# Two hybrid attention layers, each followed by a routed mixture of experts

A Trainium2 kernel in raw Bass, and a series of changes to it. Each change is traced through the code, then its result is given.

The kernel runs two layers over 256 tokens of width 1024; each layer is a 16-head attention mixer followed by a grouped top-two mixture of 32 experts. The sync engine streams the projection and expert weights through a ring of 16 buffers, the tensor engine multiplies into PSUM banks, and the scalar and vector engines evacuate and transform the results. Experts run in 8 batches of 4 with 32 token slots each: one-hot matrices gather tokens, and a weighted matrix scatters the outputs back into `x`. A main round always runs, and seven extra rounds run when some expert has more than 32 tokens; otherwise an `Else` adds the skipped semaphore counts. Explicit semaphores, two `Signals` sets among them, order the accesses across engines and, the tensor engine's own matmuls and transposes apart, within them.

## The inputs

The reference program's inputs, by name, type and shape:

~~~text
x: float32 [1, 256, 1024]
mix_norm: float32 [2, 1024]
ffn_norm: float32 [2, 1024]
ab_w_in: float32 [1, 1024, 2304]
a_q_norm: float32 [1, 64]
a_k_norm: float32 [1, 64]
b_q_norm: float32 [1, 64]
b_k_norm: float32 [1, 64]
b_sink: float32 [1, 8]
ab_w_out: float32 [1, 1024, 1024]
c_w_in: float32 [1, 1024, 1536]
c_q_norm: float32 [1, 64]
c_k_norm: float32 [1, 64]
c_w_out: float32 [1, 1024, 1024]
moe_group_w: float32 [2, 1024, 4]
moe_group_b: float32 [2, 4]
moe_expert_w: float32 [2, 4, 1024, 8]
moe_expert_b: float32 [2, 4, 8]
moe_w_gate: float32 [2, 4, 8, 1024, 256]
moe_w_up: float32 [2, 4, 8, 1024, 256]
moe_w_down: float32 [2, 4, 8, 256, 1024]
~~~

## The kernel

This version passes the check below. Parts that the changes do not touch are left out, as marked.

~~~python
from contextlib import ExitStack
import numpy as np
import concourse.bass as bass
from concourse import mybir
ALU = mybir.AluOpType
ACT = mybir.ActivationFunctionType
F32 = mybir.dt.float32
I32 = mybir.dt.int32
AX = mybir.AxisListType.X
P = 128
D = 1024
SEQ = 256
NT = SEQ // P
NC = D // P
HD = 64
HEADS = 16
A_HEADS = B_HEADS = 8
GRID_W = 64
EPS = 1e-6
GROUPS, PER_GROUP = 4, 8
EXPERTS = GROUPS * PER_GROUP
DFF = 256
NR = GROUPS + EXPERTS
SLOTS = 32
ROUNDS = SEQ // SLOTS
BATCH = 4
BATCHES = EXPERTS // BATCH
HALF = 512
FAR = 1e30
UNIT = 2048
RING = 16
STAGE = BATCH
PER_BATCH = 3 * STAGE
PER_ROUND = 3 * EXPERTS
LOOP = 4
SLABS = (9, 6)
OUTS = 4
C_IDENT = 0
C_TRI = C_IDENT + P
C_ONES = C_TRI + P
C_IOTA = C_ONES + P
C_REV4 = C_IOTA + P
C_REV32 = C_REV4 + GROUPS
C_BASE = C_REV32 + EXPERTS
C_DIST = C_BASE + EXPERTS
C_MA = C_DIST + NT * SEQ
C_MB = C_MA + NT * SEQ
C_KEEP = C_MB + NT * SEQ
C_COS = C_KEEP
C_SIN = C_COS + NT * HD
C_ALL = C_SIN + NT * HD
# ... lines 52 to 79 left out
def slope(i):
    return float(np.float32(2.0 ** (-8.0 * (i + 1) / HEADS)))
def first_unit(layer, part):
    at = 0 if layer == 0 else SLABS[0] + OUTS + PER_ROUND
    return at + {"in": 0, "out": SLABS[layer], "experts": SLABS[layer] + OUTS}[part]
def hybrid_moe_kernel(nc, x_d, mix_norm, ffn_norm, ab_w_in, a_q_norm, a_k_norm, b_q_norm, b_k_norm, b_sink,
                      ab_w_out, c_w_in, c_q_norm, c_k_norm, c_w_out, moe_group_w, moe_group_b, moe_expert_w,
                      moe_expert_b, moe_w_gate, moe_w_up, moe_w_down, cst_d, out_d):
    with ExitStack() as ctx:
        def sb(name, shape, dt=F32):
            return ctx.enter_context(nc.sbuf_tensor(name, shape, dt))
        def sem(name):
            return ctx.enter_context(nc.semaphore(name))
# ... lines 93 to 110 left out
        rstd = sb("rstd", [P, NT])
        newton = sb("newton", [P, 2, NT * 4])
        head_ss = sb("head_ss", [P, NT * 4])
        head_rs = sb("head_rs", [P, NT * 4])
        negmax = sb("negmax", [P, 2, NT])
        rowsum = sb("rowsum", [P, 2, NT])
        rowinv = sb("rowinv", [P, 2, NT])
        sink_e = sb("sink_e", [P, 2, NT])
        logit = sb("logit", [P, NT, NR])
        r_g = sb("r_g", [P, 6, NT, GROUPS])
        r_s = sb("r_s", [P, 12, NT])
        rank = sb("rank", [P, 2, NT])
        first_slot = sb("first_slot", [P, 2, NT])
# ... lines 124 to 128 left out
        banks = ctx.enter_context(nc.psum_tensor("banks", [P, 8, HALF], F32))
        HT_TILES = 20
        headsT = area[:, 0:HT_TILES * SEQ].rearrange("p (n t) -> p n t", t=SEQ)
        KEYS = 8
        VW = 640
# ... lines 134 to 149 left out
        def work3(i):
            return work[:, 2 * i * HALF:2 * (i + 1) * HALF]
# ... lines 152 to 162 left out
        def bank(i):
            return banks[:, i, :]
        def bank2(i, a):
            return banks[:, i, :].rearrange("p (a b) -> p a b", a=a)
        Y_MIX = [[6, 7], [0, 1]]
        Y_MOE = [[4, 5], [6, 7]]
# ... lines 169 to 220 left out
                self.hiddenT = sem(name + "_hiddenT_ready")
                self.out_ps = sem(name + "_first_half_in_psum")
                self.out_a = sem(name + "_outputs_by_act")
                self.out_v = sem(name + "_outputs_by_dve")
                self.y_ps = sem(name + "_sums_in_psum")
                self.added = sem(name + "_sums_added")
        main, extra = Signals("main"), Signals("extra")
        s_done = sem("output_stored")
        def loaded(n):
            return 16 * (n // RING + 1)
        class Round:
            def __init__(self, sig, layer, first_batch, unit0, turns):
                self.sig, self.layer, self.first = sig, layer, first_batch
                self.unit0, self.turns = unit0, turns
            def batches_before(self, step, place):
                return self.first + (LOOP * step + place)
# ... lines 237 to 244 left out
        PER_SLOTS = 6
        def residual_ready(eng, m):
            if m == 0:
                eng.wait_ge(s_x, 16 * NT)
            elif m % 2:
                eng.wait_ge(s_x0, NT * (m + 1) // 2)
            else:
                eng.wait_ge(main.added, BATCHES * m // 2)
                eng.wait_ge(extra.added, (ROUNDS - 1) * BATCHES * m // 2)
        def over_batches(eng, body):
            with eng.Fori(0, BATCHES // LOOP) as step:
                for place in range(LOOP):
                    body(step, place)
        def all_rounds(eng, layer, one_round, counts, after=None):
            one_round(Round(main, layer, BATCHES * layer, first_unit(layer, "experts"), 0), 0)
            eng.wait_ge(s_most, layer + 1)
            most = eng.value_load(most_i[0:1, 0:1], min_val=0, max_val=SEQ)
            with eng.If(most > SLOTS):
                with eng.Fori(1, ROUNDS) as rnd:
                    before = (ROUNDS - 1) * layer - 1 + rnd
                    one_round(Round(extra, layer, before * BATCHES, 0, before * (PER_ROUND // RING)), rnd)
                if after:
                    after()
            with eng.Else():
                for s, per_round in counts:
                    eng.sem_inc(s, (ROUNDS - 1) * per_round)
        def head_place(layer, h):
            if layer == 1:
                return h // 2, KEYS + 2 * (h // 4) + h % 2, HD * (h // 4)
            if h < A_HEADS:
                return h // 2, KEYS + h, HD * h
            return h // 2, KEYS + A_HEADS + 2 * ((h - 8) // 4) + h % 2, 512 + HD * ((h - 8) // 4)
        SLAB_PLAN = [
# ... lines 278 to 282 left out
        TURNS = [[], []]
# ... lines 284 to 294 left out
        NORMED = [(lay, s) for lay in range(2) for s in range(SLABS[lay]) if SLAB_PLAN[lay][s][0] != "values"]
# ... lines 296 to 299 left out
            if SLAB_PLAN[layer][s][0] == "shared4":
                return normed[:, part, :].rearrange("p (t n) -> p t n", t=NT)
            return normed[:, k, :].rearrange("p (t n) -> p t n", t=NT)
        block = ctx.enter_context(nc.Block())
        @block.sync
        def _(sp):
            for t in range(NT):
                sp.dma_start(x[:, t, :], x_d[0, t * P:(t + 1) * P, :]).then_inc(s_x, 16)
            sp.dma_start(cst[:, C_IDENT:C_IDENT + P], cst_d[:, C_IDENT:C_IDENT + P]).then_inc(s_first, 16)
            for m in range(2):
                sp.dma_start(gains[:, m:4:2, :], (mix_norm, ffn_norm)[m].rearrange("l (p c) -> p l c", c=NC))\
                    .then_inc(s_first, 16)
            def room(n):
                if n >= RING:
                    sp.wait_ge(s_used, n - RING + 1)
            def load_in(layer, s):
                w_in = (ab_w_in, c_w_in)[layer][0].rearrange("(p c) n -> p c n", c=NC)
                n = first_unit(layer, "in") + s
                room(n)
                sp.dma_start(ring[n % RING][:, :].rearrange("p (c n) -> p c n", c=NC),
                             w_in[:, :, 256 * s:256 * s + 256]).then_inc(s_unit[n % RING], 16)
            def load_small():
                sp.dma_start(cst[:, P:C_KEEP], cst_d[:, P:C_KEEP]).then_inc(s_small, 16)
                sp.dma_start(raw_rope, cst_d[:, C_KEEP:C_ALL]).then_inc(s_small, 16)
                for c, g in enumerate((a_q_norm, a_k_norm, b_q_norm, b_k_norm)):
                    for r in range(2):
                        sp.dma_start(head_g[r * HD:(r + 1) * HD, c:c + 1], g[0].rearrange("(p c) -> p c", c=1))\
                            .then_inc(s_small, 16)
                sp.dma_start(gq_bc[:, :], c_q_norm[0].partition_broadcast(P)).then_inc(s_small, 16)
                sp.dma_start(gk_bc[:, :], c_k_norm[0].partition_broadcast(P)).then_inc(s_small, 16)
                sp.dma_start(sink[:, :], b_sink[0].partition_broadcast(P)).then_inc(s_small, 16)
                sp.dma_start(raw_gw, moe_group_w.rearrange("l (p c) g -> p l (c g)", c=NC)).then_inc(s_small, 16)
                for l in range(2):
                    sp.dma_start(raw_ew[:, l, :, :], moe_expert_w[l].rearrange("g (p c) e -> p g (c e)", c=NC))\
                        .then_inc(s_small, 16)
                    sp.dma_start(router_b[:, l, 0:GROUPS], moe_group_b[l].partition_broadcast(P)).then_inc(s_small, 16)
                    sp.dma_start(router_b[:, l, GROUPS:NR],
                                 moe_expert_b[l].rearrange("g e -> (g e)").partition_broadcast(P)).then_inc(s_small, 16)
            for layer in range(2):
# ... lines 339 to 343 left out
                for s in range(OUTS):
                    n = first_unit(layer, "out") + s
                    room(n)
                    sp.dma_start(ring[n % RING][:, :].rearrange("p (c n) -> p c n", c=2),
                                 w_out[256 * s:256 * s + 256, :].rearrange("(c p) n -> p c n", p=P))\
                        .then_inc(s_unit[n % RING], 16)
                gate = moe_w_gate[layer].rearrange("g e (p c) f -> (g e) p (c f)", c=NC)
                up = moe_w_up[layer].rearrange("g e (p c) f -> (g e) p (c f)", c=NC)
                down = moe_w_down[layer].rearrange("g e (c p) n -> (g e) p c n", p=P)
                def load_round(rd, rnd):
                    sig = rd.sig
                    if sig is extra:
                        sp.wait_ge(s_used, first_unit(layer, "experts") + PER_ROUND)
                        sp.wait_ge(sig.used, RING * rd.turns)
                    for b in range(BATCHES):
                        for stage, w in enumerate((gate, up, down)):
                            for j in range(STAGE):
                                k = rd.unit0 + PER_BATCH * b + STAGE * stage + j
                                if k >= RING:
                                    sp.wait_ge(sig.used, RING * rd.turns + k - RING + 1)
                                e = BATCH * b + j
                                if stage < 2:
                                    src, dst = w[e], ring[k % RING][:, :]
                                else:
                                    src, dst = w[e], ring[k % RING][:, :].rearrange("p (c n) -> p c n", c=2)
                                sp.dma_start(dst, src).then_inc(sig.unit[k % RING], 16)
                def last_used():
                    sp.wait_ge(extra.used, (ROUNDS - 1) * PER_ROUND * (layer + 1))
                all_rounds(sp, layer, load_round, [(u, 16 * PER_ROUND // RING) for u in extra.unit], last_used)
            sp.wait_ge(main.added, 2 * BATCHES)
            sp.wait_ge(extra.added, 2 * (ROUNDS - 1) * BATCHES)
            for t in range(NT):
                sp.dma_start(out_d[0, t * P:(t + 1) * P, :], x[:, t, :]).then_inc(s_done, 16)
            sp.wait_ge(s_done, 16 * NT)
        SMALL = 2 + 8 + 3 + 1 + 2 * 3
        @block.gpsimd
        def _(pool):
            n = [0]
            def link(ins):
                n[0] += 1
                ins.then_inc(s_pchain, 1)
                pool.wait_ge(s_pchain, n[0])
            pool.wait_ge(s_first, 48)
            pool.wait_ge(s_small, 16 * SMALL)
            for c in (0, 2):
                link(nc.gpsimd.tensor_scalar(head_g[:, c:c + 1], head_g[:, c:c + 1], -1.0, None, ALU.mult))
            for c in (1, 3):
                link(nc.gpsimd.tensor_scalar(head_g[:, c:c + 1], head_g[:, c:c + 1], 8.0, None, ALU.mult))
            nc.gpsimd.tensor_scalar(neg_sink[:, :], sink[:, :], -1.0, None, ALU.mult).then_inc(s_prep, 1)
            def table(h):
                if h >= 2:
                    pool.wait_ge(s_sc, 2 * (h - 1))
                mask = (C_MA, C_MB)[h // A_HEADS]
                i = 2 * h if h < A_HEADS else 2 * (h - A_HEADS) + 1
                b = bias[:, h % 2, :, :].rearrange("p t k -> p (t k)")
                link(nc.gpsimd.tensor_scalar(b, cst[:, C_DIST:C_DIST + HALF], slope(i), None, ALU.mult))
                nc.gpsimd.tensor_tensor(b, b, cst[:, mask:mask + HALF], ALU.add).then_inc(s_bias, 1)
            keys = area[:, KEYS * SEQ:HT_TILES * SEQ]
            nc.gpsimd.memset(keys, 0.0).then_inc(s_zero, 1)
            for h in range(2):
                table(h)
            for layer in range(2):
                nc.gpsimd.tensor_copy(router_w[:, layer, :, 0:GROUPS],
                                      raw_gw[:, layer, :].rearrange("p (c g) -> p c g", c=NC)).then_inc(s_prep, 1)
                for g in range(GROUPS):
                    a = GROUPS + g * PER_GROUP
                    nc.gpsimd.tensor_copy(router_w[:, layer, :, a:a + PER_GROUP],
                                          raw_ew[:, layer, g, :].rearrange("p (c e) -> p c e", c=NC))\
                        .then_inc(s_prep, 1)
            for i, (g, scale) in enumerate(((gq_bc, -1.0), (gk_bc, 8.0))):
                link(nc.gpsimd.tensor_scalar(g[:, :], g[:, :], scale, None, ALU.mult))
                for t in range(NT):
                    nc.gpsimd.tensor_tensor(rope[:, 2 * i, t, :], raw_rope[:, HD * t:HD * t + HD],
                                            g[:, :], ALU.mult).then_inc(s_prep, 1)
                    for b in range(2):
                        sin_v = raw_rope[:, HD * (NT + t):HD * (NT + t + 1)].rearrange("p (a b j) -> p a b j", a=2, b=2)
                        nc.gpsimd.tensor_tensor(
                            rope[:, 2 * i + 1, t, :].rearrange("p (a b j) -> p a b j", a=2, b=2)[:, :, b, :],
                            sin_v[:, :, b, :],
                            g[:, :].rearrange("p (a b j) -> p a b j", a=2, b=2)[:, :, 1 - b, :],
                            ALU.mult).then_inc(s_prep, 1)
            for h in range(2, HEADS):
                table(h)
            pool.wait_ge(s_tok, NT * 3)
            nc.gpsimd.memset(keys, 0.0).then_inc(s_zero, 1)
        PREP = 1 + 2 * (1 + GROUPS) + 2 * NT * 3
        @block.tensor
        def _(pe):
            def transpose_tokens(m):
                if m == 0:
                    pe.wait_ge(s_first, 48)
                for pair in range(NC // 2):
                    for c in range(2):
                        for t in range(NT):
                            if pair == 0 and c == 0:
                                pe.wait_ge(s_tok, NT * m + t + 1)
                            a = (c * NT + t) * P
                            ins = pe.transpose(bank(2 + pair)[:, a:a + P], tokens[:, t, 2 * pair + c, :], ident)
                    ins.then_inc(s_tokT_ps, 1)
            def tokT_ready(m):
                pe.wait_ge(s_tokT_a, 4 * (m + 1))
                pe.wait_ge(s_tokT_v, 2 * (m + 1))
# ... lines 446 to 509 left out
            def project_out(layer, u):
                n = first_unit(layer, "out") + u
                pe.wait_ge(s_att, HEADS // 2 * layer + 2 * u + 2)
                pe.wait_ge(s_unit[n % RING], loaded(n))
                w = ring[n % RING][:, :].rearrange("p (c n) -> p c n", c=2)
                for t in range(NT):
# ... lines 516 to 522 left out
            def router(layer):
                if layer == 0:
                    pe.wait_ge(s_prep, PREP)
                for t in range(NT):
                    for c in range(NC):
                        ins = pe.matmul(bank(6)[:, t * NR:(t + 1) * NR], tokT[:, c, t * P:(t + 1) * P],
                                        router_w[:, layer, c, :], start=(c == 0), stop=(c == NC - 1))
                ins.then_inc(s_rl_ps, 1)
                pe.wait_ge(s_pick, layer + 1)
                picked = r_e[:, 7, :, :]
                for t in range(NT):
                    pe.matmul(bank(1)[:, 0:EXPERTS], ones, picked[:, t, :], start=(t == 0), stop=(t == NT - 1))
                for t in range(NT):
                    o = bank(0)[:, t * EXPERTS:(t + 1) * EXPERTS]
                    for b in range(t):
                        pe.matmul(o, ones, picked[:, b, :], start=(b == 0), stop=False)
                    ins = pe.matmul(o, tri, picked[:, t, :], start=(t == 0), stop=True)
                ins.then_inc(s_pos_ps, 1)
            def experts(rd, rnd):
                sig, layer = rd.sig, rd.layer
                if sig is extra:
                    pe.wait_ge(main.added, BATCHES * (layer + 1))
                else:
                    pe.wait_ge(s_most, layer + 1)
                def batch(step, place):
                    g = rd.batches_before(step, place)
                    def arrived(stage):
                        for j in range(STAGE):
                            pe.wait_ge(sig.unit[rd.ring_slot(place, stage, j)], rd.unit_loaded(step, place, stage, j))
                    pe.wait_ge(sig.onehot, g + 1)
                    pe.wait_ge(sig.added, g)
                    for c in range(NC):
                        for t in range(NT):
                            ins = pe.matmul(bank(4 + c // 4)[:, c % 4 * P:(c % 4 + 1) * P], tokens[:, t, c, :],
                                            onehot[:, 0, t, :], start=(t == 0), stop=(t == NT - 1))
                        if c % 4 == 3:
                            ins.then_inc(sig.gather_ps, 1)
                    pe.wait_ge(sig.weighted, g + 1)
                    for t in range(NT):
                        ins = pe.transpose(bank(7)[:, t * P:(t + 1) * P], weighted[:, t, :], ident)
                    ins.then_inc(sig.scatter_ps, 1)
                    pe.wait_ge(sig.gather, 2 * (g + 1))
                    pe.wait_ge(sig.hidden, g)
                    for stage in range(2):
                        arrived(stage)
                        for c in range(NC):
                            for j in range(BATCH):
                                w = ring[rd.ring_slot(place, stage, j)][:, :].rearrange("p (c n) -> p c n", c=NC)
                                ins = pe.matmul(bank(stage)[j * SLOTS:(j + 1) * SLOTS, 0:DFF],
                                                gathered[:, 0, c, j * SLOTS:(j + 1) * SLOTS], w[:, c, :],
                                                start=(c == 0), stop=(c == NC - 1))
                        ins.then_inc(sig.used, STAGE)
                    pe.wait_ge(sig.hidden, g + 1)
                    for k in range(2):
                        ins = pe.transpose(bank(6)[:, k * P:(k + 1) * P], hidden[:, k * P:(k + 1) * P], ident)
                    ins.then_inc(sig.hiddenT_ps, 1)
                    pe.wait_ge(sig.hiddenT, g + 1)
                    pe.wait_ge(sig.out_a, g)
                    pe.wait_ge(sig.out_v, g)
                    arrived(2)
                    for half in range(2):
                        for k in range(2):
                            for j in range(BATCH):
                                w = ring[rd.ring_slot(place, 2, j)][:, :].rearrange("p (c n) -> p c n", c=2)
                                ins = pe.matmul(bank(2 + half)[j * SLOTS:(j + 1) * SLOTS, :],
                                                hiddenT[:, k, j * SLOTS:(j + 1) * SLOTS],
                                                w[:, k, half * HALF:(half + 1) * HALF],
                                                start=(k == 0), stop=(k == 1))
                        if half == 0:
                            ins.then_inc(sig.out_ps, 1)
                        else:
                            ins.then_inc(sig.used, STAGE)
                    pe.wait_ge(sig.scatter, g + 1)
                    for half in range(2):
                        pe.wait_ge((sig.out_a, sig.out_v)[half], g + 1)
                        for t in range(NT):
                            pe.matmul(bank(Y_MOE[t][half]), scatter[:, t * P:(t + 1) * P],
                                      outputs[:, half * HALF:(half + 1) * HALF],
                                      start=True, stop=True).then_inc(sig.y_ps, 1)
                over_batches(pe, batch)
            for layer in range(2):
                transpose_tokens(2 * layer)
                tokT_ready(2 * layer)
                for s in range(SLABS[layer] + 1):
                    if s < SLABS[layer]:
                        slab(layer, s)
                    if s >= 1:
# ... lines 610 to 616 left out
                        turn_prob(layer, h - 1)
                for u in range(OUTS):
                    project_out(layer, u)
                transpose_tokens(2 * layer + 1)
                tokT_ready(2 * layer + 1)
                router(layer)
                all_rounds(pe, layer, experts, [
                    (extra.used, PER_ROUND), (extra.gather_ps, 2 * BATCHES), (extra.scatter_ps, BATCHES),
                    (extra.hiddenT_ps, BATCHES), (extra.out_ps, BATCHES), (extra.y_ps, 4 * BATCHES)])
        @block.scalar
        def _(act):
            def square_sum(m):
                residual_ready(act, m)
                nc.scalar.activation(work3(0), x[:, 0, :], ACT.Square,
                                     accum_out=sumsq[:, 0:1]).then_inc(s_sq, 1)
            def take_tokT(m):
                if m == 0:
                    act.wait_ge(s_first, 48)
                for pair in (0, 2):
                    act.wait_ge(s_tokT_ps, 4 * m + pair + 1)
                    for c in range(2):
                        k = 2 * pair + c
                        nc.scalar.activation(tokT[:, k, :], bank2(2 + pair, 2)[:, c, :], ACT.Copy,
                                             scale=gains[:, m, k:k + 1]).then_inc(s_tokT_a, 1)
            def slab(layer, s):
                kind, col, _ = SLAB_PLAN[layer][s]
                act.wait_ge(s_used, first_unit(layer, "in") + s + 1)
                ps = bank2(s % 2, NT)
                if kind == "values":
# ... lines 646 to 651 left out
                if i >= 2:
                    act.wait_ge(s_slab, i - 1)
                nc.scalar.activation(square[:, i % 2, 0:NT * w].rearrange("p (t n) -> p t n", t=NT), ps[:, :, 0:w],
                                     ACT.Square).then_inc(s_sqh, 1)
            def take_heads(layer, s):
                i = turns_before(layer, s)
                for (ts, tile, g, part) in TURNS[layer]:
                    if ts != s:
                        continue
                    act.wait_ge(s_hT_ps, i + 1)
                    if i == 0:
                        act.wait_ge(s_prep, PREP)
                    scale = 1.0 if layer else head_g[:, g:g + 1]
                    ps = bank2(2 + i % 2, 2)
                    if tile < KEYS:
                        nc.scalar.activation(headsT[:, tile:tile + 2, :], ps, ACT.Copy, scale=scale).then_inc(s_hT, 1)
                    else:
                        act.wait_ge(s_zero, layer + 1)
                        for r in range(2):
                            rows = slice(r * HD, (r + 1) * HD)
# ... lines 672 to 675 left out
            def exponentials(layer, h):
                g = HEADS * layer + h
                act.wait_ge(s_sc, NT * (g + 1))
                if h >= 2:
                    act.wait_ge(s_pT_ps, g - 1)
                for t in range(NT):
                    src = score[:, h % 2, t, :] if layer == 0 else bank2(h % 2, NT)[:, t, :]
# ... lines 683 to 689 left out
            def take_probT(layer, h):
                g = HEADS * layer + h
                act.wait_ge(s_pT_ps, g + 1)
                act.wait_ge(s_pv_ps, HEADS // 2 * layer + h // 2)
                nc.scalar.activation(probT[:, h % 2, :, :], bank2(2 + h % 2, NT), ACT.Copy).then_inc(s_pT, 1)
            def take_att(layer, i):
                act.wait_ge(s_pv_ps, HEADS // 2 * layer + i + 1)
                nc.scalar.activation(attT[:, i, :], bank(4 + i % 2)[:, 0:SEQ], ACT.Copy).then_inc(s_att, 1)
            def router(layer):
                act.wait_ge(s_rd, 2 * layer + 1)
                nc.scalar.activation(r_g[:, 5, :, :], r_g[:, 4, :, :], ACT.Exp).then_inc(s_re, 1)
                act.wait_ge(s_rd, 2 * layer + 2)
                nc.scalar.activation(r_s[:, 6, :], r_s[:, 5, :], ACT.Exp).then_inc(s_re, 1)
            def experts(rd, rnd):
                sig = rd.sig
                def batch(step, place):
                    g = rd.batches_before(step, place)
                    act.wait_ge(sig.scatter_ps, g + 1)
                    nc.scalar.activation(scatter, bank(7)[:, 0:SEQ], ACT.Copy).then_inc(sig.scatter, 1)
                    act.wait_ge(sig.used, rd.units_used(step, place, 0))
                    act.wait_ge(sig.hidden, g)
                    nc.scalar.activation(silu, bank(0)[:, 0:DFF], ACT.Silu).then_inc(sig.silu, 1)
                    act.wait_ge(sig.hiddenT_ps, g + 1)
                    nc.scalar.activation(hiddenT, bank2(6, 4)[:, 0:2, :], ACT.Copy).then_inc(sig.hiddenT, 1)
                    act.wait_ge(sig.out_ps, g + 1)
                    nc.scalar.activation(outputs[:, 0:HALF], bank(2), ACT.Copy).then_inc(sig.out_a, 1)
                over_batches(act, batch)
            for layer in range(2):
                square_sum(2 * layer)
                take_tokT(2 * layer)
                for s in range(SLABS[layer] + 1):
                    if s < SLABS[layer]:
                        slab(layer, s)
                    if s >= 1:
# ... lines 724 to 728 left out
                        take_att(layer, (h - 3) // 2)
                    if 1 <= h <= HEADS:
                        take_probT(layer, h - 1)
                square_sum(2 * layer + 1)
                take_tokT(2 * layer + 1)
                router(layer)
                all_rounds(act, layer, experts, [
                    (extra.scatter, BATCHES), (extra.silu, BATCHES), (extra.hiddenT, BATCHES),
                    (extra.out_a, BATCHES)])
        @block.vector
        def _(dve):
            n = [0]
            V = nc.vector
            def link(ins):
                n[0] += 1
                ins.then_inc(s_dve, 1)
                dve.wait_ge(s_dve, n[0])
# ... lines 746 to 753 left out
            def normalise(m):
                residual_ready(dve, m)
                link(V.tensor_tensor_reduce(work3(1), x[:, 1, :], x[:, 1, :],
                                            1.0, 0.0, ALU.mult, ALU.add, sumsq[:, 1:2]))
                dve.wait_ge(s_sq, m + 1)
                link(V.tensor_scalar(mean[:, :], sumsq[:, :], 1.0 / D, EPS, ALU.mult, ALU.add))
                inverse_root(rstd[:, :], mean[:, :], NT)
                for t in range(NT):
                    V.tensor_scalar(tokens[:, t, :, :], x[:, t, :].rearrange("q (p c) -> q c p", c=NC),
                                    rstd[:, t:t + 1], None, ALU.mult).then_inc(s_tok, 1)
            def take_tokT(m):
                if m == 0:
                    dve.wait_ge(s_first, 48)
                for pair in (1, 3):
                    dve.wait_ge(s_tokT_ps, 4 * m + pair + 1)
                    V.tensor_tensor(tokT[:, 2 * pair:2 * pair + 2, :], bank2(2 + pair, 2),
                                    gains[:, m, 2 * pair:2 * pair + 2].unsqueeze(2).to_broadcast([P, 2, SEQ]),
                                    ALU.mult).then_inc(s_tokT_v, 1)
            def slab(layer, s):
# ... lines 773 to 821 left out
                if kind == "heads":
                    V.tensor_tensor(normed[:, i % 2, :], rot[:, 0, :], rot[:, 1, :], ALU.add).then_inc(s_slab, 1)
                else:
                    for part in range(2):
# ... lines 826 to 853 left out
                                    ALU.min).then_inc(s_sc, NT)
            def normalise_prob(layer, h):
                g, b = HEADS * layer + h, h % 2
                dve.wait_ge(s_p, g + 1)
                if layer == 0 and h >= A_HEADS:
                    link(V.tensor_tensor(rowsum[:, b, :], rowsum[:, b, :], sink_e[:, b, :], ALU.add))
                link(V.reciprocal(rowinv[:, b, :], rowsum[:, b, :]))
                for t in range(NT):
                    ins = V.tensor_scalar(prob[:, b, t, :], prob[:, b, t, :], rowinv[:, b, t:t + 1], None, ALU.mult)
                ins.then_inc(s_norm, 1)
            def residual(where, done, value):
                dve.wait_ge(done, value)
                for t in range(NT):
                    for half in range(2):
                        xs = x[:, t, half * HALF:(half + 1) * HALF]
# ... lines 869 to 874 left out
            def router(layer):
                G = [r_g[:, i, :, :] for i in range(6)]
                E = [r_e[:, i, :, :] for i in range(8)]
                S = [r_s[:, i, :] for i in range(12)]
                rev4 = cst[:, C_REV4:C_REV4 + GROUPS].unsqueeze(1).to_broadcast([P, NT, GROUPS])
                rev32 = cst[:, C_REV32:C_REV32 + EXPERTS].unsqueeze(1).to_broadcast([P, NT, EXPERTS])
                def over(s, k):
                    return s.unsqueeze(2).to_broadcast([P, NT, k])
                dve.wait_ge(s_rl_ps, layer + 1)
                link(V.tensor_tensor(logit[:, :, :], bank(6)[:, 0:NT * NR].rearrange("p (t n) -> p t n", t=NT),
                                     router_b[:, layer, :].unsqueeze(1).to_broadcast([P, NT, NR]), ALU.add))
                lg, le = logit[:, :, 0:GROUPS], logit[:, :, GROUPS:NR]
                link(V.tensor_reduce(S[0], lg, AX, ALU.max))
                V.tensor_tensor(G[4], lg, over(S[0], GROUPS), ALU.subtract).then_inc(s_rd, 1)
                link(V.tensor_tensor(G[0], lg, over(S[0], GROUPS), ALU.is_equal))
                link(V.tensor_tensor(G[1], G[0], rev4, ALU.mult))
                link(V.tensor_reduce(S[1], G[1], AX, ALU.max))
                link(V.tensor_tensor(G[2], G[1], over(S[1], GROUPS), ALU.is_equal))
                link(V.tensor_scalar(G[3], G[2], -1.0, 1.0e37, ALU.add, ALU.mult))
                link(V.tensor_tensor(E[0].rearrange("p t (g e) -> p t g e", g=GROUPS),
                                     le.rearrange("p t (g e) -> p t g e", g=GROUPS),
                                     G[3].unsqueeze(3).to_broadcast([P, NT, GROUPS, PER_GROUP]), ALU.add))
                def best(src, top, onehot):
                    link(V.tensor_reduce(top, src, AX, ALU.max))
                    link(V.tensor_tensor(E[1], src, over(top, EXPERTS), ALU.is_equal))
                    link(V.tensor_tensor(E[2], E[1], rev32, ALU.mult))
                    link(V.tensor_reduce(S[2], E[2], AX, ALU.max))
                    link(V.tensor_tensor(onehot, E[2], over(S[2], EXPERTS), ALU.is_equal))
                best(E[0], S[3], E[3])
                link(V.scalar_tensor_tensor(E[4], E[3], -3.0e37, E[0], ALU.mult, ALU.add))
                best(E[4], S[4], E[5])
                V.tensor_tensor(r_e[:, 7, :, :], E[3], E[5], ALU.add).then_inc(s_pick, 1)
                V.tensor_tensor(S[5], S[4], S[3], ALU.subtract).then_inc(s_rd, 1)
                dve.wait_ge(s_re, 2 * layer + 2)
                link(V.tensor_reduce(S[7], G[5], AX, ALU.add))
                link(V.tensor_scalar(S[8], S[6], 1.0, None, ALU.add))
                link(V.tensor_tensor(S[9], S[8], S[7], ALU.mult))
                link(V.reciprocal(weight[:, 0, :], S[9]))
                link(V.tensor_tensor(weight[:, 1, :], weight[:, 0, :], S[6], ALU.mult))
                base = cst[:, C_BASE:C_BASE + EXPERTS].unsqueeze(1).to_broadcast([P, NT, EXPERTS])
                for i in range(2):
                    link(V.tensor_tensor(E[6], base, E[3 + 2 * i], ALU.mult))
                    link(V.tensor_reduce(first_slot[:, i, :], E[6], AX, ALU.add))
                dve.wait_ge(s_pos_ps, layer + 1)
                pos = bank(0)[:, 0:NT * EXPERTS].rearrange("p (t e) -> p t e", t=NT)
                for i in range(2):
                    link(V.tensor_tensor(E[6], pos, E[3 + 2 * i], ALU.mult))
                    link(V.tensor_reduce(rank[:, i, :], E[6], AX, ALU.add))
                link(V.tensor_reduce(most_f[:, :], bank(1)[0:1, 0:EXPERTS], AX, ALU.max))
                V.tensor_copy(most_i[:, :], most_f[:, :]).then_inc(s_most, 1)
            def experts(rd, rnd):
                sig = rd.sig
                def flat(v):
                    return v.rearrange("p i t -> p (i t)")
                links = [0]
                def then(ins):
                    links[0] += 1
                    ins.then_inc(sig.slots, 1)
                    dve.wait_ge(sig.slots, PER_SLOTS * rounds + links[0])
                rounds = rd.layer if sig is main else (ROUNDS - 1) * rd.layer - 1 + rnd
                if sig is extra:
                    dve.wait_ge(main.chain, 8 * BATCHES * (rd.layer + 1))
                if sig is extra or rd.layer:
                    dve.wait_ge(sig.chain, 8 * rd.first)
                if sig is extra:
                    then(V.tensor_scalar(flat(rank[:, :, :]), flat(rank[:, :, :]), -float(SLOTS), None, ALU.add))
                else:
                    then(V.memset(flat(inside[:, 1, :, :]), 0.0))
                lo, both = flat(inside[:, 0, :, :]), flat(inside[:, 1, :, :])
                fr, fs = flat(rank[:, :, :]), flat(slot[:, :, :])
                then(V.tensor_scalar(lo, fr, 0.0, None, ALU.is_ge))
                then(V.scalar_tensor_tensor(both, fr, float(SLOTS), lo, ALU.is_lt, ALU.mult))
                then(V.tensor_scalar(lo, both, -1.0, 1.0e6, ALU.add, ALU.mult))
                then(V.tensor_tensor(fs, fr, flat(first_slot[:, :, :]), ALU.add))
                V.tensor_tensor(fs, fs, lo, ALU.add).then_inc(sig.slots, 1)
                assert links[0] == PER_SLOTS - 1
                def batch(step, place):
                    g = rd.batches_before(step, place)
                    dve.wait_ge(sig.slots, PER_SLOTS * (rounds + 1))
                    dve.wait_ge(sig.chain, 8 * g)
                    dve.wait_ge(sig.gather_ps, 2 * g)
                    dve.wait_ge(sig.added, g)
                    for t in range(NT):
                        V.tensor_scalar(onehot[:, 1, t, :], iota, slot[:, 0, t:t + 1], None, ALU.is_equal)\
                            .then_inc(sig.chain, 1)
                    dve.wait_ge(sig.chain, 8 * g + 2)
                    for t in range(NT):
                        ins = V.scalar_tensor_tensor(onehot[:, 0, t, :], iota, slot[:, 1, t:t + 1], onehot[:, 1, t, :],
                                                     ALU.is_equal, ALU.add)
                    ins.then_inc(sig.onehot, 1)
                    dve.wait_ge(sig.scatter_ps, g)
                    dve.wait_ge(sig.onehot, g + 1)
                    for t in range(NT):
                        V.tensor_scalar(onehot[:, 1, t, :], iota, slot[:, 0, t:t + 1], weight[:, 0, t:t + 1],
                                        ALU.is_equal, ALU.mult).then_inc(sig.chain, 1)
                        V.tensor_scalar(weighted2[:, t, :], iota, slot[:, 1, t:t + 1], weight[:, 1, t:t + 1],
                                        ALU.is_equal, ALU.mult).then_inc(sig.chain, 1)
                    dve.wait_ge(sig.chain, 8 * g + 6)
                    V.tensor_tensor(weighted[:, :, :], onehot[:, 1, :, :], weighted2[:, :, :], ALU.add)\
                        .then_inc(sig.weighted, 1)
                    V.tensor_scalar(fs, fs, -float(P), None, ALU.add).then_inc(sig.chain, 2)
                    for h in range(2):
                        dve.wait_ge(sig.gather_ps, 2 * g + h + 1)
                        V.tensor_tensor(gathered[:, 0, 4 * h:4 * h + 4, :], bank2(4 + h, 4),
                                        gains[:, 2 * rd.layer + 1, 4 * h:4 * h + 4].unsqueeze(2)
                                        .to_broadcast([P, 4, P]), ALU.mult).then_inc(sig.gather, 1)
                    dve.wait_ge(sig.used, rd.units_used(step, place, 1))
                    dve.wait_ge(sig.silu, g + 1)
                    V.tensor_tensor(hidden, bank(1)[:, 0:DFF], silu, ALU.mult).then_inc(sig.hidden, 1)
                    dve.wait_ge(sig.used, rd.units_used(step, place, 2))
                    V.tensor_copy(outputs[:, HALF:D], bank(3)).then_inc(sig.out_v, 1)
                    for half in range(2):
                        for t in range(NT):
                            dve.wait_ge(sig.y_ps, 4 * g + 2 * half + t + 1)
                            xs = x[:, t, half * HALF:(half + 1) * HALF]
                            ins = V.tensor_tensor(xs, bank(Y_MOE[t][half]), xs, ALU.add)
                    ins.then_inc(sig.added, 1)
                over_batches(dve, batch)
            for layer in range(2):
                normalise(2 * layer)
                take_tokT(2 * layer)
                for s in range(SLABS[layer]):
                    slab(layer, s)
                for h in range(HEADS + 1):
                    if h < HEADS:
                        maxima(layer, h)
                    if h >= 1:
                        normalise_prob(layer, h - 1)
                residual(Y_MIX, s_used, first_unit(layer, "experts"))
                normalise(2 * layer + 1)
                take_tokT(2 * layer + 1)
                router(layer)
                all_rounds(dve, layer, experts, [
                    (extra.slots, PER_SLOTS), (extra.chain, 8 * BATCHES), (extra.onehot, BATCHES),
                    (extra.weighted, BATCHES), (extra.gather, 2 * BATCHES), (extra.hidden, BATCHES),
                    (extra.out_v, BATCHES), (extra.added, BATCHES)])
_INS = ['x', 'mix_norm', 'ffn_norm', 'ab_w_in', 'a_q_norm', 'a_k_norm', 'b_q_norm', 'b_k_norm', 'b_sink',
        'ab_w_out', 'c_w_in', 'c_q_norm', 'c_k_norm', 'c_w_out', 'moe_group_w', 'moe_group_b', 'moe_expert_w',
        'moe_expert_b', 'moe_w_gate', 'moe_w_up', 'moe_w_down']
def kernel(**inputs):
    import concourse.bacc as bacc
    from concourse.bass_utils import run_bass_kernel_spmd
    nc = bacc.Bacc("TRN2", target_bir_lowering=False, num_devices=1)
    arrays, args = {}, []
    for name in _INS + ["shape_constants"]:
        a = shape_constants() if name == "shape_constants" else np.ascontiguousarray(inputs[name])
        arrays[f"in_{name}"] = a
        args.append(nc.dram_tensor(f"in_{name}", a.shape, F32, kind="ExternalInput").ap())
    out = nc.dram_tensor("out_x", (1, SEQ, D), F32, kind="ExternalOutput").ap()
# ... lines 1024 to 1027 left out
~~~

## The check

Each version is built for the chip and then run in the instruction-level simulator with its race detector on. The run must end, and the outputs must be finite and agree with the reference within bounds. A version can fail by a data race (a PSUM bank conflict among them), a semaphore race, a deadlock, NaN or inf, wrong values, a read of memory that it has not written, or a refusal by the build. The simulator fills memory that was never written with NaN and refuses most reads of bytes that still belong to an earlier tile.

## Change 1, to the kernel above

~~~diff
--- before.py
+++ after.py
@@ -224,6 +224,11 @@
                 self.out_v = sem(name + "_outputs_by_dve")
                 self.y_ps = sem(name + "_sums_in_psum")
                 self.added = sem(name + "_sums_added")
+                self.by_pe = [(self.gather_ps, 2), (self.scatter_ps, 1), (self.hiddenT_ps, 1), (self.out_ps, 1),
+                              (self.y_ps, 2 * NT)]
+                self.by_act = [(self.scatter, 1), (self.silu, 1), (self.hiddenT, 1), (self.out_a, 1)]
+                self.by_dve = [(self.chain, 8), (self.onehot, 1), (self.weighted, 1), (self.gather, 2),
+                               (self.hidden, 1), (self.out_v, 1), (self.added, 1)]
         main, extra = Signals("main"), Signals("extra")
         s_done = sem("output_stored")
         def loaded(n):
@@ -249,25 +254,31 @@
             elif m % 2:
                 eng.wait_ge(s_x0, NT * (m + 1) // 2)
             else:
-                eng.wait_ge(main.added, BATCHES * m // 2)
-                eng.wait_ge(extra.added, (ROUNDS - 1) * BATCHES * m // 2)
+                eng.wait_ge(main.added, BATCHES * m // 2 + 1)
+                eng.wait_ge(extra.added, (ROUNDS - 1) * BATCHES * m // 2 + 1)
         def over_batches(eng, body):
             with eng.Fori(0, BATCHES // LOOP) as step:
                 for place in range(LOOP):
                     body(step, place)
+        def start_signals(eng, *signals):
+            for per_batch in signals:
+                for s, count in per_batch:
+                    eng.sem_inc(s, count)
         def all_rounds(eng, layer, one_round, counts, after=None):
-            one_round(Round(main, layer, BATCHES * layer, first_unit(layer, "experts"), 0), 0)
+            one_round(Round(main, layer, BATCHES * layer + 1, first_unit(layer, "experts"), 0), 0)
             eng.wait_ge(s_most, layer + 1)
             most = eng.value_load(most_i[0:1, 0:1], min_val=0, max_val=SEQ)
             with eng.If(most > SLOTS):
                 with eng.Fori(1, ROUNDS) as rnd:
                     before = (ROUNDS - 1) * layer - 1 + rnd
-                    one_round(Round(extra, layer, before * BATCHES, 0, before * (PER_ROUND // RING)), rnd)
+                    one_round(Round(extra, layer, before * BATCHES + 1, 0, before * (PER_ROUND // RING) + 1), rnd)
                 if after:
                     after()
             with eng.Else():
-                for s, per_round in counts:
-                    eng.sem_inc(s, (ROUNDS - 1) * per_round)
+                for s, count in counts:
+                    eng.sem_inc(s, (ROUNDS - 1) * count)
+        def per_round(per_batch):
+            return [(s, BATCHES * count) for s, count in per_batch]
         def head_place(layer, h):
             if layer == 1:
                 return h // 2, KEYS + 2 * (h // 4) + h % 2, HD * (h // 4)
@@ -541,7 +552,7 @@
             def experts(rd, rnd):
                 sig, layer = rd.sig, rd.layer
                 if sig is extra:
-                    pe.wait_ge(main.added, BATCHES * (layer + 1))
+                    pe.wait_ge(main.added, BATCHES * (layer + 1) + 1)
                 else:
                     pe.wait_ge(s_most, layer + 1)
                 def batch(step, place):
@@ -600,6 +611,8 @@
                                       outputs[:, half * HALF:(half + 1) * HALF],
                                       start=True, stop=True).then_inc(sig.y_ps, 1)
                 over_batches(pe, batch)
+            start_signals(pe, main.by_pe, extra.by_pe)
+            pe.sem_inc(extra.used, RING)
             for layer in range(2):
                 transpose_tokens(2 * layer)
                 tokT_ready(2 * layer)
@@ -620,9 +633,7 @@
                 transpose_tokens(2 * layer + 1)
                 tokT_ready(2 * layer + 1)
                 router(layer)
-                all_rounds(pe, layer, experts, [
-                    (extra.used, PER_ROUND), (extra.gather_ps, 2 * BATCHES), (extra.scatter_ps, BATCHES),
-                    (extra.hiddenT_ps, BATCHES), (extra.out_ps, BATCHES), (extra.y_ps, 4 * BATCHES)])
+                all_rounds(pe, layer, experts, [(extra.used, PER_ROUND)] + per_round(extra.by_pe))
         @block.scalar
         def _(act):
             def square_sum(m):
@@ -714,6 +725,7 @@
                     act.wait_ge(sig.out_ps, g + 1)
                     nc.scalar.activation(outputs[:, 0:HALF], bank(2), ACT.Copy).then_inc(sig.out_a, 1)
                 over_batches(act, batch)
+            start_signals(act, main.by_act, extra.by_act)
             for layer in range(2):
                 square_sum(2 * layer)
                 take_tokT(2 * layer)
@@ -732,9 +744,7 @@
                 square_sum(2 * layer + 1)
                 take_tokT(2 * layer + 1)
                 router(layer)
-                all_rounds(act, layer, experts, [
-                    (extra.scatter, BATCHES), (extra.silu, BATCHES), (extra.hiddenT, BATCHES),
-                    (extra.out_a, BATCHES)])
+                all_rounds(act, layer, experts, per_round(extra.by_act))
         @block.vector
         def _(dve):
             n = [0]
@@ -933,7 +943,7 @@
                     dve.wait_ge(sig.slots, PER_SLOTS * rounds + links[0])
                 rounds = rd.layer if sig is main else (ROUNDS - 1) * rd.layer - 1 + rnd
                 if sig is extra:
-                    dve.wait_ge(main.chain, 8 * BATCHES * (rd.layer + 1))
+                    dve.wait_ge(main.chain, 8 * (BATCHES * (rd.layer + 1) + 1))
                 if sig is extra or rd.layer:
                     dve.wait_ge(sig.chain, 8 * rd.first)
                 if sig is extra:
@@ -990,6 +1000,7 @@
                             ins = V.tensor_tensor(xs, bank(Y_MOE[t][half]), xs, ALU.add)
                     ins.then_inc(sig.added, 1)
                 over_batches(dve, batch)
+            start_signals(dve, main.by_dve, extra.by_dve)
             for layer in range(2):
                 normalise(2 * layer)
                 take_tokT(2 * layer)
@@ -1004,10 +1015,7 @@
                 normalise(2 * layer + 1)
                 take_tokT(2 * layer + 1)
                 router(layer)
-                all_rounds(dve, layer, experts, [
-                    (extra.slots, PER_SLOTS), (extra.chain, 8 * BATCHES), (extra.onehot, BATCHES),
-                    (extra.weighted, BATCHES), (extra.gather, 2 * BATCHES), (extra.hidden, BATCHES),
-                    (extra.out_v, BATCHES), (extra.added, BATCHES)])
+                all_rounds(dve, layer, experts, [(extra.slots, PER_SLOTS)] + per_round(extra.by_dve))
 _INS = ['x', 'mix_norm', 'ffn_norm', 'ab_w_in', 'a_q_norm', 'a_k_norm', 'b_q_norm', 'b_k_norm', 'b_sink',
         'ab_w_out', 'c_w_in', 'c_q_norm', 'c_k_norm', 'c_w_out', 'moe_group_w', 'moe_group_b', 'moe_expert_w',
         'moe_expert_b', 'moe_w_gate', 'moe_w_up', 'moe_w_down']
~~~

The change raises the per-batch semaphores of `main` and `extra` by one batch, and `extra.used` by `RING`, at kernel start, and shifts many waits and the `Round` offsets to match. Two things are to be checked: whether the increments of `extra.unit` reach the values that the tensor engine's `arrived` awaits, and whether `sync`'s waits on `main.added`, `extra.added` and `extra.used` still cover the last batch.

Each extra round issues 96 loads over 16 slots, so every `extra.unit` gains 6 × 16 = 96. The diff raises the `turns` given to an extra `Round` by one and starts no `extra.unit`; the body of `unit_loaded` is left out. `arrived` meets `extra` only inside the `If`, so with `most` at or below 32 that place is never reached.

On every path `main.added` starts at 1 and gains 1 per batch, 17 in all. `sp.wait_ge(main.added, 2 * BATCHES)` asks for 16, met after 15 of 16 batches. Through the two `Else` increments `extra.added` goes 1, 57, 113, against 112. The second increment stands behind the last batch's four adds, but the Trainium skill, "PSUM — Partial Sum Buffer", states that the sequencer's own instructions await dispatch, not completion.

So `V.tensor_tensor(xs, bank(Y_MOE[t][half]), xs, ALU.add)` may still be writing `x` when `sync` stores it: a data race. `last_used`, 16 units short, runs only in the `If`.

Verdict: it fails with a data race.

Result: the version failed with a data race.

~~~text
RaceCondition: Single-core race (core 0)
READ(x) without proper synchronization with prior op WRITE(x) which is DVE instruction #870, but this READ is only synchronized with DVE instructions through #869. The current op is SDMA packets on HWDGE queue of SP (qSPDynamicHW) engines 0,1,2,3,4,5,6,7,8,9,10,11,12,13,14,15 (#240 on engine 0).
Prior Instruction I-7330 : DVE TensorTensor wait:S[main_sums_in_psum]>=R[DVE_tmp_7327] out=[dt.float32@x_set:[[2048, 128], [1, 512]]] in=[dt.float32@banks_set+2048:[[4096, 128], [1, 512]], dt.float32@x_set:[[2048, 128], [1, 512]]] op=AluOpType.add 
[cut]
~~~

## Change 2, to the kernel above

~~~diff
--- before.py
+++ after.py
@@ -367,9 +367,9 @@
                                 else:
                                     src, dst = w[e], ring[k % RING][:, :].rearrange("p (c n) -> p c n", c=2)
                                 sp.dma_start(dst, src).then_inc(sig.unit[k % RING], 16)
-                def last_used():
-                    sp.wait_ge(extra.used, (ROUNDS - 1) * PER_ROUND * (layer + 1))
-                all_rounds(sp, layer, load_round, [(u, 16 * PER_ROUND // RING) for u in extra.unit], last_used)
+                    if sig is extra:
+                        sp.wait_ge(sig.used, RING * rd.turns + PER_ROUND)
+                all_rounds(sp, layer, load_round, [(u, 16 * PER_ROUND // RING) for u in extra.unit])
             sp.wait_ge(main.added, 2 * BATCHES)
             sp.wait_ge(extra.added, 2 * (ROUNDS - 1) * BATCHES)
             for t in range(NT):
~~~

The change drops `last_used` and instead makes `load_round` wait on `sig.used` at the end of every extra round. Two things are to be checked: whether the wait of the last extra round covers every unit before the next layer's loads reuse `ring`, and whether the tensor engine can raise `extra.used` by `PER_ROUND` in each round without any load queued behind that wait.

A layer's last extra round has `rnd` = 7, so `before` is 7 * layer + 6 and `rd.turns` is six times that. The new wait asks for 96 * (7 * layer + 6) + 96 = 672 * (layer + 1), the value in `last_used`. The tensor engine raises `extra.used` by 4 in three stages of 8 batches, 96 per round and 672 per layer; its `Else` adds the same 672. Each increment in a round rides on a matmul, and matmuls complete in program order, so the count means all units were read. Where the extra rounds ran, `sync` issues the next layer's loads only behind this wait.

The wait stands after the `for b in range(BATCHES)` loop, so all 96 `sp.dma_start` calls of the round precede it. In `experts`, `arrived` asks for units of that same round; the other batch waits are on signals that the tensor, scalar and vector engines raise for each other. No load of the next round is needed for `extra.used` to gain 96, so the wait is always met. A main round skips it.

Verdict: it passes the check.

Result: the version passed the check.

## Change 3, on top of change 2

~~~diff
--- before.py
+++ after.py
@@ -114,7 +114,7 @@
         head_rs = sb("head_rs", [P, NT * 4])
         negmax = sb("negmax", [P, 2, NT])
         rowsum = sb("rowsum", [P, 2, NT])
-        rowinv = sb("rowinv", [P, 2, NT])
+        rowinv = sb("rowinv", [P, NT])
         sink_e = sb("sink_e", [P, 2, NT])
         logit = sb("logit", [P, NT, NR])
         r_g = sb("r_g", [P, 6, NT, GROUPS])
@@ -255,7 +255,7 @@
             with eng.Fori(0, BATCHES // LOOP) as step:
                 for place in range(LOOP):
                     body(step, place)
-        def all_rounds(eng, layer, one_round, counts, after=None):
+        def all_rounds(eng, layer, one_round, counts):
             one_round(Round(main, layer, BATCHES * layer, first_unit(layer, "experts"), 0), 0)
             eng.wait_ge(s_most, layer + 1)
             most = eng.value_load(most_i[0:1, 0:1], min_val=0, max_val=SEQ)
@@ -263,8 +263,6 @@
                 with eng.Fori(1, ROUNDS) as rnd:
                     before = (ROUNDS - 1) * layer - 1 + rnd
                     one_round(Round(extra, layer, before * BATCHES, 0, before * (PER_ROUND // RING)), rnd)
-                if after:
-                    after()
             with eng.Else():
                 for s, per_round in counts:
                     eng.sem_inc(s, (ROUNDS - 1) * per_round)
@@ -354,7 +352,6 @@
                     sig = rd.sig
                     if sig is extra:
                         sp.wait_ge(s_used, first_unit(layer, "experts") + PER_ROUND)
-                        sp.wait_ge(sig.used, RING * rd.turns)
                     for b in range(BATCHES):
                         for stage, w in enumerate((gate, up, down)):
                             for j in range(STAGE):
@@ -857,9 +854,9 @@
                 dve.wait_ge(s_p, g + 1)
                 if layer == 0 and h >= A_HEADS:
                     link(V.tensor_tensor(rowsum[:, b, :], rowsum[:, b, :], sink_e[:, b, :], ALU.add))
-                link(V.reciprocal(rowinv[:, b, :], rowsum[:, b, :]))
-                for t in range(NT):
-                    ins = V.tensor_scalar(prob[:, b, t, :], prob[:, b, t, :], rowinv[:, b, t:t + 1], None, ALU.mult)
+                link(V.reciprocal(rowinv[:, :], rowsum[:, b, :]))
+                for t in range(NT):
+                    ins = V.tensor_scalar(prob[:, b, t, :], prob[:, b, t, :], rowinv[:, t:t + 1], None, ALU.mult)
                 ins.then_inc(s_norm, 1)
             def residual(where, done, value):
                 dve.wait_ge(done, value)
@@ -933,10 +930,6 @@
                     dve.wait_ge(sig.slots, PER_SLOTS * rounds + links[0])
                 rounds = rd.layer if sig is main else (ROUNDS - 1) * rd.layer - 1 + rnd
                 if sig is extra:
-                    dve.wait_ge(main.chain, 8 * BATCHES * (rd.layer + 1))
-                if sig is extra or rd.layer:
-                    dve.wait_ge(sig.chain, 8 * rd.first)
-                if sig is extra:
                     then(V.tensor_scalar(flat(rank[:, :, :]), flat(rank[:, :, :]), -float(SLOTS), None, ALU.add))
                 else:
                     then(V.memset(flat(inside[:, 1, :, :]), 0.0))
@@ -946,12 +939,10 @@
                 then(V.scalar_tensor_tensor(both, fr, float(SLOTS), lo, ALU.is_lt, ALU.mult))
                 then(V.tensor_scalar(lo, both, -1.0, 1.0e6, ALU.add, ALU.mult))
                 then(V.tensor_tensor(fs, fr, flat(first_slot[:, :, :]), ALU.add))
-                V.tensor_tensor(fs, fs, lo, ALU.add).then_inc(sig.slots, 1)
-                assert links[0] == PER_SLOTS - 1
+                then(V.tensor_tensor(fs, fs, lo, ALU.add))
+                assert links[0] == PER_SLOTS
                 def batch(step, place):
                     g = rd.batches_before(step, place)
-                    dve.wait_ge(sig.slots, PER_SLOTS * (rounds + 1))
-                    dve.wait_ge(sig.chain, 8 * g)
                     dve.wait_ge(sig.gather_ps, 2 * g)
                     dve.wait_ge(sig.added, g)
                     for t in range(NT):
@@ -963,7 +954,6 @@
                                                      ALU.is_equal, ALU.add)
                     ins.then_inc(sig.onehot, 1)
                     dve.wait_ge(sig.scatter_ps, g)
-                    dve.wait_ge(sig.onehot, g + 1)
                     for t in range(NT):
                         V.tensor_scalar(onehot[:, 1, t, :], iota, slot[:, 0, t:t + 1], weight[:, 0, t:t + 1],
                                         ALU.is_equal, ALU.mult).then_inc(sig.chain, 1)
@@ -989,6 +979,7 @@
                             xs = x[:, t, half * HALF:(half + 1) * HALF]
                             ins = V.tensor_tensor(xs, bank(Y_MOE[t][half]), xs, ALU.add)
                     ins.then_inc(sig.added, 1)
+                    dve.wait_ge(sig.chain, 8 * g + 8)
                 over_batches(dve, batch)
             for layer in range(2):
                 normalise(2 * layer)
~~~

The change makes `rowinv` single-buffered, removes several waits on `sync` and the vector engine, and adds a `sig.chain` wait at the end of each batch. Two things are to be checked: whether `rowinv` and `onehot[:, 1]` are overwritten only after their last readers finish, and whether the remaining waits order `slot` and the `ring` slots across batches and rounds.

In `normalise_prob` the reciprocal into `rowinv` is linked ahead of its two readers. For heads 8 to 15 of layer 0 the linked `rowsum` add stands between one head's readers and the next reciprocal; elsewhere that stretch includes `maxima`, partly left out, except before head 15 of layer 1, where a wait on `s_p` alone stands. `onehot` breaks earlier, in layer 0.

`V.scalar_tensor_tensor(onehot[:, 0, t, :], ...)` reads `onehot[:, 1, t, :]` for t = 0 and 1, and the next `V.tensor_scalar` overwrites it. The wait for `8 * g + 2` stands before those reads. After them only `dve.wait_ge(sig.scatter_ps, g)` remains, which speaks of earlier batches and is met at 0 when g = 0. The t = 1 read raises `sig.onehot`, which the vector engine no longer awaits. In layer 0's first batch the write at t = 0 follows its read by issue alone: a data race. The t = 1 read stands in between on a first-in, first-out queue, yet no awaited semaphore shows that the read at t = 0 has finished, and the check's rule is broken.

`slot` is covered, since `chain` gains 2 + 4 + 2 = 8 per batch, and `ring` by the wait ending each extra round.

Verdict: it fails with a data race.

Result: the version failed with a data race.

~~~text
RaceCondition: Single-core race (core 0)
WRITE(area) without proper synchronization with prior op READ(area) which is DVE instruction #313, but this WRITE is only synchronized with DVE instructions through #312.
Prior Instruction I-5931 : DVE TensorScalarPtr wait:S[main_batch_chain]>=R[DVE_tmp_5928] out=[dt.float32@area_set+3072:[[7424, 128], [1, 128]]] in=[dt.float32@cst_set+384:[[2116, 128], [1, 128]], dt.float32@slot_set+2:[[4, 128], [1, 1]], dt.float32@area_set+3328:[[7424, 128], [1, 128]]] op0=AluOpType.is_equal reverse0=False op1=AluOpType.add reverse1=False apply_transpose=False is_tensor_scalar_addr=False is_scalar_tensor_tensor=True is_tensor_tensor_scan=False negate_second_output=False 
[cut]
~~~

## Change 4, to the kernel above

~~~diff
--- before.py
+++ after.py
@@ -224,6 +224,11 @@
                 self.out_v = sem(name + "_outputs_by_dve")
                 self.y_ps = sem(name + "_sums_in_psum")
                 self.added = sem(name + "_sums_added")
+                self.by_pe = [(self.gather_ps, 2), (self.scatter_ps, 1), (self.hiddenT_ps, 1), (self.out_ps, 1),
+                              (self.y_ps, 2 * NT)]
+                self.by_act = [(self.scatter, 1), (self.silu, 1), (self.hiddenT, 1), (self.out_a, 1)]
+                self.by_dve = [(self.chain, 8), (self.onehot, 1), (self.weighted, 1), (self.gather, 2),
+                               (self.hidden, 1), (self.out_v, 1), (self.added, 1)]
         main, extra = Signals("main"), Signals("extra")
         s_done = sem("output_stored")
         def loaded(n):
@@ -249,25 +254,31 @@
             elif m % 2:
                 eng.wait_ge(s_x0, NT * (m + 1) // 2)
             else:
-                eng.wait_ge(main.added, BATCHES * m // 2)
-                eng.wait_ge(extra.added, (ROUNDS - 1) * BATCHES * m // 2)
+                eng.wait_ge(main.added, BATCHES * m // 2 + 1)
+                eng.wait_ge(extra.added, (ROUNDS - 1) * BATCHES * m // 2 + 1)
         def over_batches(eng, body):
             with eng.Fori(0, BATCHES // LOOP) as step:
                 for place in range(LOOP):
                     body(step, place)
+        def start_signals(eng, *signals):
+            for per_batch in signals:
+                for s, count in per_batch:
+                    eng.sem_inc(s, count)
         def all_rounds(eng, layer, one_round, counts, after=None):
-            one_round(Round(main, layer, BATCHES * layer, first_unit(layer, "experts"), 0), 0)
+            one_round(Round(main, layer, BATCHES * layer + 1, first_unit(layer, "experts"), 0), 0)
             eng.wait_ge(s_most, layer + 1)
             most = eng.value_load(most_i[0:1, 0:1], min_val=0, max_val=SEQ)
             with eng.If(most > SLOTS):
                 with eng.Fori(1, ROUNDS) as rnd:
                     before = (ROUNDS - 1) * layer - 1 + rnd
-                    one_round(Round(extra, layer, before * BATCHES, 0, before * (PER_ROUND // RING)), rnd)
+                    one_round(Round(extra, layer, before * BATCHES + 1, 0, before * (PER_ROUND // RING) + 1), rnd)
                 if after:
                     after()
             with eng.Else():
-                for s, per_round in counts:
-                    eng.sem_inc(s, (ROUNDS - 1) * per_round)
+                for s, count in counts:
+                    eng.sem_inc(s, (ROUNDS - 1) * count)
+        def per_round(per_batch):
+            return [(s, BATCHES * count) for s, count in per_batch]
         def head_place(layer, h):
             if layer == 1:
                 return h // 2, KEYS + 2 * (h // 4) + h % 2, HD * (h // 4)
@@ -303,6 +314,8 @@
         block = ctx.enter_context(nc.Block())
         @block.sync
         def _(sp):
+            for u in extra.unit:
+                sp.sem_inc(u, 16)
             for t in range(NT):
                 sp.dma_start(x[:, t, :], x_d[0, t * P:(t + 1) * P, :]).then_inc(s_x, 16)
             sp.dma_start(cst[:, C_IDENT:C_IDENT + P], cst_d[:, C_IDENT:C_IDENT + P]).then_inc(s_first, 16)
@@ -600,6 +613,8 @@
                                       outputs[:, half * HALF:(half + 1) * HALF],
                                       start=True, stop=True).then_inc(sig.y_ps, 1)
                 over_batches(pe, batch)
+            start_signals(pe, main.by_pe, extra.by_pe)
+            pe.sem_inc(extra.used, RING)
             for layer in range(2):
                 transpose_tokens(2 * layer)
                 tokT_ready(2 * layer)
@@ -620,9 +635,7 @@
                 transpose_tokens(2 * layer + 1)
                 tokT_ready(2 * layer + 1)
                 router(layer)
-                all_rounds(pe, layer, experts, [
-                    (extra.used, PER_ROUND), (extra.gather_ps, 2 * BATCHES), (extra.scatter_ps, BATCHES),
-                    (extra.hiddenT_ps, BATCHES), (extra.out_ps, BATCHES), (extra.y_ps, 4 * BATCHES)])
+                all_rounds(pe, layer, experts, [(extra.used, PER_ROUND)] + per_round(extra.by_pe))
         @block.scalar
         def _(act):
             def square_sum(m):
@@ -714,6 +727,7 @@
                     act.wait_ge(sig.out_ps, g + 1)
                     nc.scalar.activation(outputs[:, 0:HALF], bank(2), ACT.Copy).then_inc(sig.out_a, 1)
                 over_batches(act, batch)
+            start_signals(act, main.by_act, extra.by_act)
             for layer in range(2):
                 square_sum(2 * layer)
                 take_tokT(2 * layer)
@@ -732,9 +746,7 @@
                 square_sum(2 * layer + 1)
                 take_tokT(2 * layer + 1)
                 router(layer)
-                all_rounds(act, layer, experts, [
-                    (extra.scatter, BATCHES), (extra.silu, BATCHES), (extra.hiddenT, BATCHES),
-                    (extra.out_a, BATCHES)])
+                all_rounds(act, layer, experts, per_round(extra.by_act))
         @block.vector
         def _(dve):
             n = [0]
@@ -933,7 +945,7 @@
                     dve.wait_ge(sig.slots, PER_SLOTS * rounds + links[0])
                 rounds = rd.layer if sig is main else (ROUNDS - 1) * rd.layer - 1 + rnd
                 if sig is extra:
-                    dve.wait_ge(main.chain, 8 * BATCHES * (rd.layer + 1))
+                    dve.wait_ge(main.chain, 8 * (BATCHES * (rd.layer + 1) + 1))
                 if sig is extra or rd.layer:
                     dve.wait_ge(sig.chain, 8 * rd.first)
                 if sig is extra:
@@ -990,6 +1002,7 @@
                             ins = V.tensor_tensor(xs, bank(Y_MOE[t][half]), xs, ALU.add)
                     ins.then_inc(sig.added, 1)
                 over_batches(dve, batch)
+            start_signals(dve, main.by_dve, extra.by_dve)
             for layer in range(2):
                 normalise(2 * layer)
                 take_tokT(2 * layer)
@@ -1004,10 +1017,7 @@
                 normalise(2 * layer + 1)
                 take_tokT(2 * layer + 1)
                 router(layer)
-                all_rounds(dve, layer, experts, [
-                    (extra.slots, PER_SLOTS), (extra.chain, 8 * BATCHES), (extra.onehot, BATCHES),
-                    (extra.weighted, BATCHES), (extra.gather, 2 * BATCHES), (extra.hidden, BATCHES),
-                    (extra.out_v, BATCHES), (extra.added, BATCHES)])
+                all_rounds(dve, layer, experts, [(extra.slots, PER_SLOTS)] + per_round(extra.by_dve))
 _INS = ['x', 'mix_norm', 'ffn_norm', 'ab_w_in', 'a_q_norm', 'a_k_norm', 'b_q_norm', 'b_k_norm', 'b_sink',
         'ab_w_out', 'c_w_in', 'c_q_norm', 'c_k_norm', 'c_w_out', 'moe_group_w', 'moe_group_b', 'moe_expert_w',
         'moe_expert_b', 'moe_w_gate', 'moe_w_up', 'moe_w_down']
~~~

The change starts the per-batch semaphores one batch up, `extra.used` at `RING` and each `extra.unit` at 16, and shifts many waits and the `Round` offsets to match. Two things are to be checked: whether the waits on `main.added` and `extra.added` in `sync` and the tensor engine's `experts` still cover the last batch, and whether `last_used` still covers every unit counted in `extra.used`.

`start_signals(dve, main.by_dve, extra.by_dve)` puts `main.added` and `extra.added` at 1. Sixteen main batches bring `main.added` to 17, while `sync` still waits for `2 * BATCHES`, 16, which 15 batches supply. `extra.added` ends at 113, while `sync` waits for 112. With both `Else` branches taken it steps from 57 to 113 by an `eng.sem_inc` that is not attached to any add, so it does not show that the last batch's four adds have landed. The stores of `x[:, t, :]` to `out_d` can then read `x` while `V.tensor_tensor(xs, bank(Y_MOE[t][half]), xs, ALU.add)` still writes it: a data race.

In `experts` the tensor engine waits for `BATCHES * (layer + 1)`, also one batch short. `extra.used` starts at 16 and gains 672 per layer, while `last_used` asks for 672 * (layer + 1), so it passes with 16 units, a whole ring, unread. Both faults sit inside the `If`; a launch that takes the `Else` twice runs neither, and breaks at the final stores.

Verdict: it fails with a data race.

Result: the version failed with a data race.

~~~text
RaceCondition: Single-core race (core 0)
READ(x) without proper synchronization with prior op WRITE(x) which is DVE instruction #870, but this READ is only synchronized with DVE instructions through #869. The current op is SDMA packets on HWDGE queue of SP (qSPDynamicHW) engines 0,1,2,3,4,5,6,7,8,9,10,11,12,13,14,15 (#240 on engine 0).
Prior Instruction I-7346 : DVE TensorTensor wait:S[main_sums_in_psum]>=R[DVE_tmp_7343] out=[dt.float32@x_set:[[2048, 128], [1, 512]]] in=[dt.float32@banks_set+2048:[[4096, 128], [1, 512]], dt.float32@x_set:[[2048, 128], [1, 512]]] op=AluOpType.add 
[cut]
~~~

## Change 5, to the kernel above

~~~diff
--- before.py
+++ after.py
@@ -933,10 +933,6 @@
                     dve.wait_ge(sig.slots, PER_SLOTS * rounds + links[0])
                 rounds = rd.layer if sig is main else (ROUNDS - 1) * rd.layer - 1 + rnd
                 if sig is extra:
-                    dve.wait_ge(main.chain, 8 * BATCHES * (rd.layer + 1))
-                if sig is extra or rd.layer:
-                    dve.wait_ge(sig.chain, 8 * rd.first)
-                if sig is extra:
                     then(V.tensor_scalar(flat(rank[:, :, :]), flat(rank[:, :, :]), -float(SLOTS), None, ALU.add))
                 else:
                     then(V.memset(flat(inside[:, 1, :, :]), 0.0))
~~~

The change removes the vector engine's waits on `main.chain` and `sig.chain` at the start of a round in `experts`. Two things are to be checked: whether the previous round's last accesses to `slot` are ordered before the new round writes `fs`, and whether the first writes to `rank` and `inside` come after every earlier access to them has finished.

In a round's last batch, six `tensor_scalar` reads of `slot` are awaited through `sig.chain` up to `8 * g + 6`, and the two `scalar_tensor_tensor` reads through `sig.onehot`. The update `V.tensor_scalar(fs, fs, -float(P), None, ALU.add)` is left. Behind it on the same engine come two `gathered` products, `hidden`, the `outputs` copy and four adds, then four `then` steps of the new round, each awaited, before the fifth writes `fs`. The awaited completion of a later op on the same engine, here of each `then` step, means that the update has finished.

`rank` is written in the router under `link`, and in the rounds it is touched only by `then` steps, each awaited. `inside` is touched by steps among the first four and by the sixth op, which reads `lo` and raises `sig.slots` to `PER_SLOTS * (rounds + 1)`. Every batch begins by awaiting that value. Both buffers are free when the next round's first step writes one of them.

Verdict: it passes the check.

Result: the version passed the check.

## Change 6, to the kernel above

~~~diff
--- before.py
+++ after.py
@@ -946,12 +946,10 @@
                 then(V.scalar_tensor_tensor(both, fr, float(SLOTS), lo, ALU.is_lt, ALU.mult))
                 then(V.tensor_scalar(lo, both, -1.0, 1.0e6, ALU.add, ALU.mult))
                 then(V.tensor_tensor(fs, fr, flat(first_slot[:, :, :]), ALU.add))
-                V.tensor_tensor(fs, fs, lo, ALU.add).then_inc(sig.slots, 1)
-                assert links[0] == PER_SLOTS - 1
+                then(V.tensor_tensor(fs, fs, lo, ALU.add))
+                assert links[0] == PER_SLOTS
                 def batch(step, place):
                     g = rd.batches_before(step, place)
-                    dve.wait_ge(sig.slots, PER_SLOTS * (rounds + 1))
-                    dve.wait_ge(sig.chain, 8 * g)
                     dve.wait_ge(sig.gather_ps, 2 * g)
                     dve.wait_ge(sig.added, g)
                     for t in range(NT):
~~~

The change waits for the last slot computation through `then` and drops the waits on `sig.slots` and `sig.chain` at the start of each batch. Two things are to be checked: whether the last wait in `then` covers the final write of `slot` before the first batch reads it, and whether the wait on `sig.added` orders the previous batch's update of `fs` before the next `onehot`.

`then` now runs six times in a round: the `rank` step or the memset, `lo`, `both`, `lo`, and two writes of `fs`. `links[0]` is 6, as the new assert demands. The sixth wait asks for `PER_SLOTS * rounds + 6`, equal to the dropped `PER_SLOTS * (rounds + 1)`, and the final write of `slot` itself raises `sig.slots` to it. It is passed before `over_batches`, so the first batch reads finished slots.

In each batch the update of `fs` is followed on the same engine by two `gathered` products, `hidden`, the `outputs` copy and four adds; the last add raises `sig.added`. The next batch awaits `sig.added` at `g`, the completion of that add. The awaited completion of a later op covers the earlier ops on the same engine, so the update, eight ops earlier, is done, as is the `weighted` sum that read `onehot[:, 1]`. Where rounds change, the waits on `main.chain` and `8 * rd.first` remain.

Verdict: it passes the check.

Result: the version passed the check.
